# A change to a kernel

A Trainium2 kernel in raw Bass. Each change is traced through the code before it is run; then its result is given, and at the end why.

## The inputs

From the reference program:

~~~python
D_MODEL = 1024
BATCH = 1
SEQ = 512
DEPTH = 2
DEC_BATCH = 8
DEC_SEQ = 1
PAST_LEN = 4096
PAGE_SIZE = 128
R_HEADS = 4
R_DK = 128
R_DV = 128
G_HEADS = 4
G_EXP = 128
G_DV = 128
M_INNER = 2 * D_MODEL
M_HEADS = 4
M_DH = M_INNER // M_HEADS
M_CONV = 4
QKV_BLOCK = 4
D_FF = 2816
CHUNK = 64
EPS = 1e-6
ROPE_BASE = 10000.0
N_EVEN = (DEPTH + 1) // 2
N_ODD = DEPTH // 2
EVEN_IN = 2 * R_HEADS * (R_DK + R_DV) + 2 * G_HEADS * (G_EXP + G_DV)
EVEN_OUT = R_HEADS * R_DV + G_HEADS * G_DV
kernel_name = 'hybrid_retention_hgrn2_mlstm_macaron_step'
~~~

The reference program's inputs, by name, type and shape:

~~~text
x_prompt: float32 [1, 512, 1024]
x_sample: float32 [8, 1, 1024]
state_ret: float32 [8, 1, 4, 128, 128]
state_hgrn: float32 [8, 1, 4, 128, 128]
state_mlstm_C: float32 [8, 1, 4, 512, 512]
state_mlstm_n: float32 [8, 1, 4, 512]
state_mlstm_m: float32 [8, 1, 4]
state_mlstm_conv: float32 [8, 1, 3, 2048]
norm_g: float32 [2, 3, 1024]
final_norm_g: float32 [1024]
ffn_w_gate: float32 [2, 2, 1024, 2816]
ffn_w_up: float32 [2, 2, 1024, 2816]
ffn_w_down: float32 [2, 2, 2816, 1024]
ev_w_in: float32 [1, 1024, 4096]
ev_w_out: float32 [1, 1024, 1024]
ret_norm_g: float32 [1, 4, 128]
hg_norm_g: float32 [1, 4, 128]
hg_lb_logits: float32 [3, 512]
ml_w_in: float32 [1, 1024, 4096]
ml_conv_w: float32 [1, 4, 2048]
ml_conv_b: float32 [1, 2048]
ml_w_q: float32 [1, 512, 4, 4]
ml_w_k: float32 [1, 512, 4, 4]
ml_w_v: float32 [1, 512, 4, 4]
ml_w_ig: float32 [1, 6144, 4]
ml_b_ig: float32 [1, 4]
ml_w_fg: float32 [1, 6144, 4]
ml_b_fg: float32 [1, 4]
ml_norm_g: float32 [1, 4, 512]
ml_skip: float32 [1, 2048]
ml_w_down: float32 [1, 2048, 1024]
~~~

## The kernel

This version passes the check below. Parts that the changes do not touch are left out, as marked.

~~~python
import math
from contextlib import ExitStack
import numpy as np
import concourse.bass as bass
from concourse import mybir
F32 = mybir.dt.float32
F32R = mybir.dt.float32r
U32 = mybir.dt.uint32
ALU = mybir.AluOpType
ACT = mybir.ActivationFunctionType
AX = mybir.AxisListType
P = 128
# ... lines 13 to 24 left out
KM = MI // P
DH = MI // NH
PAST = 4096
EPS = 1e-6
# ... lines 29 to 34 left out
V1_ROWS = 76
V_CW, V_CB, V_MG, V_SK = 0, 64, 80, 96
V2_ROWS = 112
C_ID, C_CAUS, C_BD, C_SEL, C_EYE = 0, 128, 256, 288, 800
C_PERS = C_EYE + NS * NS
# ... lines 40 to 45 left out
def shape_tables():
    pers = np.zeros((P, C_PERS), np.float32)
    pers[:, C_ID:C_ID + P] = np.eye(P)
    s, t = np.arange(P)[:, None], np.arange(P)[None, :]
    pers[:, C_CAUS:C_CAUS + P] = np.where(t >= s, 0.0, -BIG)
    pers[:, C_BD:C_BD + 32] = (np.arange(P)[:, None] // 4 == np.arange(32)[None, :])
    for h in range(NH):
        for r in (0, 64, 96):
            pers[r + h, C_SEL + h * P:C_SEL + (h + 1) * P] = 1.0
    pers[:, C_EYE:C_EYE + NS * NS] = np.eye(NS).reshape(1, -1)
    ev = np.zeros((P, E_COLS), np.float32)
    half = 64
    inv = np.float32(10000.0) ** (-np.arange(half, dtype=np.float32) / np.float32(half))
    pos = np.concatenate([np.arange(TP), np.full(NS, PAST)]).astype(np.float32)
    ang = (pos[:, None] * inv[None, :]).astype(np.float32)
    cos, sin = np.cos(ang).T, np.sin(ang).T
    ev[:, E_COS:E_COS + T] = np.concatenate([cos, cos])
    ev[:, E_SIN:E_SIN + T] = np.concatenate([-sin, sin])
    ss, tt = np.arange(P)[:, None], np.arange(TP)[None, :]
    for h in range(NH):
        lg = math.log(1.0 - 2.0 ** (-5.0 - h))
        ev[:, E_D + h * TP:E_D + (h + 1) * TP] = np.where(tt >= ss, np.exp(lg * np.maximum(tt - ss, 0)), 0.0)
        for c in range(NC):
            ev[:, E_KDEC + c * NH + h] = np.exp(lg * (TP - 1 - c * P - np.arange(P)))
    for n, b in enumerate(LEVELS + [0]):
        if b:
            m = (s // (2 * b) == t // (2 * b)) & (s % (2 * b) < b) & (t % (2 * b) >= b)
        else:
            m = s == t
        ev[:, E_MASK + n * P:E_MASK + (n + 1) * P] = m
    ev[:, E_RESET:E_RESET + TP] = (np.arange(TP) % P != 0)[None]
    return pers, ev
def hybrid_trunk(nc, a, o):
    ctx = ExitStack()
    with ctx:
        sems = {}
        CARRY = {"o_qk": ("g_s", 32), "o_qke": ("g_cp", 32), "o_tok": ("g_le", 28), "o_tke": ("g_ee", 28), "o_e": ("g_lv", 28),
                 "o_s": ("g_x", 8), "o_p": ("g_b", 8), "o_num": ("g_qk", 8), "o_h": ("e_rot", 8), "o_sq": ("g_o", 4),
                 "o_ss": ("g_ss", 4), "o_sd": ("g_sd", 4), "o_v": ("g_nm", 4), "o_y": ("hn_y", 8), "o_yh": ("hn_hi", 8),
                 "o_yl": ("hn_lo", 8), "o_c": ("r_s", 16), "o_n": ("g_z", 4), "o_bd": ("g_tr", 4), "o_dm": ("g_vt", 4),
                 "o_nm": ("g_u", 4), "o_row": ("g_pv", 4), "c_qk": ("r_p", 16), "c_out": ("r_tr", 4), "o_pn": ("r_kd", 4),
                 "o_ds": ("r_vt", 4), "o_den": ("r_pv", 4), "o_gu": ("r_o", 4), "o_ab": ("r_st", 4), "o_vc": ("r_ss", 4),
                 "c_q": ("r_sd", 4), "o_ne": ("es_o", 2), "c_fa": ("es_k", 2), "s_row": ("es_q", 2), "o_sa": ("st_q", 16), "o_ks": ("g_k", 4),
                 "o_dg": ("g_f", 4), "u_dec": ("e_kv", 16), "u_new": ("e_new", 16),
                 "y_sent": ("ld_x", 80), "y_half": ("x_tr", 8),
                 "gt_mm": ("vec_tr", 1), "gt_g8": ("lb_exp", 1), "gt_fg": ("e_tr", 2), "gt_f": ("es_v", 2), "gt_l": ("es_ve", 2),
                 "gt_c": ("es_sd", 2), "gt_cc": ("es_ss", 2), "conv_tr": ("es_y", 2), "rec": ("es_hi", 2), "var": ("es_lo", 2),
                 "n_tr": ("cbuf_tr", 1), "n_out": ("cbuf", 1), "y_tr": ("r_g", 4), "y_out": ("e_af", 12), "r_rc": ("ones", 1), "r_bc": ("ld_pers", 16)}
        def S(name):
            name = CARRY[name][0] if name in CARRY else name
            if name not in sems:
                sems[name] = ctx.enter_context(nc.semaphore("s_" + name))
            return sems[name]
        def reach(name, n):
            return S(name), n + (CARRY[name][1] if name in CARRY else 0)
        def ld_count(u, j, elsewhere):
            return 8 * (u - elsewhere - j % 2) + 16
        base = (nc.sbuf_base + 63) // 64 * 64
        avail = nc.sbuf_usable_end - base
        cur = [0]
        def place(name, shape, dt=F32, at=None):
            size = (int(np.prod(shape[1:])) * 4 + 31) // 32 * 32
            offset = cur[0] if at is None else at
            if at is None:
                cur[0] += size
            assert offset + size <= avail, (name, offset + size, avail)
            return nc.alloc_sbuf_tensor_at("m_" + name, list(shape), dt, offset=base + offset)
        x = place("x", [P, KD, T])
        pers = place("pers", [P, C_PERS])
        vec1 = place("vec1", [P, V1_ROWS + 1])
        eps_n = vec1[:, V1_ROWS:V1_ROWS + 1]
        vec2 = place("vec2", [P, V2_ROWS])
        ones = place("ones", [P, P])
        lbv = place("lbv", [P, 8, NH])
        acc_at = cur[0]
        acc = place("acc", [P, T])
        rstd = place("rstd", [P, T])
        tmp = [place(f"tmp{i}", [P, T]) for i in range(4)]
        w_at = cur[0]
        w_raw = place("w_raw", [P, 2, KU * P])
        w_hi = place("w_hi", [P, 2, KU * P], F32R)
        w_lo = place("w_lo", [P, 2, KU * P], F32R)
        w_end = cur[0]
        n_at = cur[0]
        n_hi = place("n_hi", [P, KD, T], F32R)
        n_lo = place("n_lo", [P, KD, T], F32R)
        n_end = cur[0]
        h_at = cur[0]
        h_hi = place("h_hi", [P, KF, T], F32R)
        h_lo = place("h_lo", [P, KF, T], F32R)
        h_end = cur[0]
        NT = KD // 2
        cur[0] = n_at
# ... lines 139 to 163 left out
        v_stage = place("v_stage", [P, 2, P], at=s_at + 4 * NT * P * 4)
# ... lines 165 to 209 left out
        cbuf = place("cbuf", [P, KM, NS * 3])
# ... lines 211 to 264 left out
        vb = [place("vb0", [P, DH], at=h_end + UR * DH * 4)[:, :], pers[:, C_SEL:C_SEL + DH]]
# ... lines 266 to 277 left out
        ps = ctx.enter_context(nc.psum_tensor("ps", [P, 8, 512], F32))
# ... lines 279 to 287 left out
        ident = pers[:, C_ID:C_ID + P]
# ... lines 289 to 293 left out
        def shaped(u):
            return S("e_af"), len([w for w in range(u + 1) if EV[w][0] in (4, 5, 7)])
# ... lines 296 to 362 left out
        def _(sp):
# ... lines 364 to 372 left out
            for r0, src, i in rows:
                sp.dma_start(v_stage[r0:r0 + src.shape[0], i, :], src).then_inc(S("ld_vec"), 16)
# ... lines 375 to 424 left out
                             wv[:, (j % 2) * kt:(j % 2 + 1) * kt, bass.ds((2 * i + j // 2) * P, P)], kt)
                        if with_update:
                            update(first_unit[name] + 4 * i + j)
                if with_update:
                    for i in range(KD // 2):
                        body(i)
                else:
                    with nc.sync.Fori(0, KD // 2) as i:
                        body(i)
            def columns(name, w, n):
                with nc.sync.Fori(0, n // 4) as i:
                    for j in range(4):
                        load(first_unit[name] + 4 * i + j, j % 2, tile_cols(w, 4 * i + j), KD)
            def state_blocks(ms):
                for m in ms:
                    if m >= 4:
                        sp.wait_ge(S("st_q"), m - 3)
                    src = a["state_hgrn" if m < NS else "state_ret"][m % NS, 0]
                    sp.dma_start(e_ring[:, m % 4], src.rearrange("h k v -> k h v")).then_inc(S(f"u_slot{m % 4}"), 16)
            def raw_load(b, wg, wu):
                q, c, i, f = BLOCKS[b]
                if q == 0 and c == 0 and i < 2:
                    sp.wait_ge(S("w_lo"), (6, 4)[raw_set(b)])
                elif c == 0 and i == 0:
                    sp.wait_ge(S("w_lo"), PLAIN_END[q])
                elif c == 0 and i == 1:
                    sp.wait_ge(S("f_tl"), NT * (q + 1))
                elif c and i == 1:
                    sp.wait_ge(S("w_lo"), DN[q] + KD)
                else:
                    sp.wait_ge(S("f_sum2"), raw_before(b) + 1)
                    sp.wait_ge(S("f_lo"), lot(raw_before(b), A_LOT))
                for m, w in enumerate((wu, wg)):
                    for e in range(2):
                        at = (2 * m + e) * NT * P
                        sp.dma_start(raw_of[raw_set(b)][:, at:at + NT * P].rearrange("p (j n) -> p j n", j=NT),
                                     w.rearrange("(j e p) n -> p e j n", p=P, e=2)[:, e, :, f * P:(f + 1) * P]).then_inc(S(f"f_ld{raw_set(b)}"), 16)
            def ffn_s(q):
                wg, wu, wd = (a[k][q, 0] for k in ("ffn_w_gate", "ffn_w_up", "ffn_w_down"))
                wv = wd.rearrange("(k p) n -> p k n", p=P)
                for i in range(2 * NPS[q]):
                    src = tile_cols((wg, wu)[i % 2], i // 2)
                    if q:
# ... lines 468 to 474 stand in the diff
                            sp.wait_ge(S("w_lo"), i - 3)
                        load(i, i % 2, src, KD, True)
                for c in range(2):
                    for b in range(FIRST[q][c] + c, LAST[q][c] + 1):
                        raw_load(b, wg, wu)
                    sp.wait_ge(S("f_sum2"), LAST[q][c])
                    sp.wait_ge(S("f_lo"), lot(LAST[q][c] - 1, A_LOT))
                    for d in range(KD):
                        load(DN[q] + KD * c + d, d % 2, wv[:, c * FB:(c + 1) * FB, d * P:(d + 1) * P], FB, d < 2)
                        if c == 0 and d == 1:
                            raw_load(FIRST[q][1], wg, wu)
            ffn_s(0)
            for u, (g, h) in enumerate(EV):
                load(first_unit["in_e"] + u, u % 2, tile_cols(a["ev_w_in"][0], 4 * g + h), KD)
                state_blocks({6: (0, 1, 2, 3), 17: (4, 5), 19: (6, 7), 21: (8, 9), 23: (10, 11), 31: (12, 13)}[u]
                             if u in (6, 17, 19, 21, 23, 31) else ())
            for d in range(KD):
                load(first_unit["out_e"] + d, d % 2, tile_cols(a["ev_w_out"][0], d), KD)
                if d == 1:
                    state_blocks((14, 15))
            ffn_plain()
            ffn_s(1)
            columns("in_o", a["ml_w_in"][0], 32)
            sp.wait_ge(S("w_mm"), first_unit["out_o"])
            sp.wait_ge(S("conv_sent"), 16 * 3)
            wd = a["ml_w_down"][0].rearrange("(k p) n -> p k n", p=P)
            def out_load(i):
                d, q = OUT_O[i]
                if i == 0:
                    sp.wait_ge(*reach("o_y", 4 * (NH - 1)))
                    sp.wait_ge(S("s_y"), NH - 1)
                if i >= OS:
                    sp.wait_ge(S("w_lo"), first_unit["out_o"] + i - OS + 1)
                sp.dma_start(o_raw[:, i % OS, :].rearrange("p (k c) -> p k c", k=4), wd[:, 4 * q:4 * q + 4, d * P:(d + 1) * P])                    .then_inc(S(f"ld_o{i % OS}"), 16)
            for n in range(NU):
                if n == NU - 12:
                    for i in range(OS):
                        out_load(i)
                if n >= CR:
                    sp.wait_ge(*multiplied(n - CR))
                sp.dma_start(c_ring[:, n % CR, :], a["state_mlstm_C"][c_block(n)]).then_inc(S(f"c_slot{n % CR}"), 16)
            for i in range(FIRST_O, len(OUT_O)):
                out_load(i)
# ... lines 518 to 531 left out
            for c in range(5):
                rows = P if c < NC else NS
                sp.wait_ge(*reach("y_out", c + 1))
# ... lines 535 to 541 left out
        def _(pool):
            nc.gpsimd.memset(ones[:, :], 1.0).then_inc(S("ones"), 1)
# ... lines 544 to 616 left out
            pool.wait_ge(S("cbuf"), 1)
# ... lines 618 to 624 left out
            def block_diag(h):
                if h:
                    pool.wait_ge(*reach("o_tok", 5 * h))
                for i in range(3):
                    ins = nc.gpsimd.tensor_tensor(bd[:, i, :, :].rearrange("p k (n o) -> p k n o", o=4),
                                                  w4[:, i, 4 * h:4 * h + 4, :].rearrange("p k (a o) -> p k a o", a=1).to_broadcast([P, 4, 32, 4]),
                                                  pers[:, C_BD:C_BD + 32].rearrange("p (a n b) -> p a n b", a=1, b=1).to_broadcast([P, 4, 32, 4]),
# ... lines 632 to 651 left out
            for h in range(NH):
# ... lines 653 to 657 left out
                nc.gpsimd.tensor_tensor(md4[:, :, :], negm_b.rearrange("p (c t) -> p c t", c=NC),
                                        pers[:, C_CAUS:C_CAUS + P].rearrange("p (a t) -> p a t", a=1).to_broadcast([P, NC, P]), ALU.add)\
# ... lines 660 to 664 left out
            pool.wait_ge(*reach("n_out", 2))
# ... lines 666 to 688 left out
        def _(act):
# ... lines 690 to 700 left out
            def norm_root(s, dst):
                act.wait_ge(S("ssq"), s + 1)
                act.wait_ge(S("lb_in"), 1)
                nc.scalar.activation(dst, pair(3), ACT.Sqrt, scale=1.0 / DM, bias=eps_n).then_inc(S("std"), 1)
            def n_high(s, k):
                act.wait_ge(S("x_add"), KD * s + k + 1)
                nc.scalar.activation(n_hi[:, k, :], x[:, k, :], ACT.Copy, scale=vec1[:, GAIN[s] + k:GAIN[s] + k + 1]).then_inc(S("xn_hi"), 1)
            def square(xs, d, dd):
                act.wait_ge(S("x_add"), KD * xs + d + 1)
                act.wait_ge(S("ones"), 1)
                nc.scalar.activation(tmp[2 + dd][:, :], x[:, d, :], ACT.Square)\
                    .then_inc(S("x_sq"), 1)
            def n_high_s(q, k):
                g = vec1[:, GAIN[NORM_S[q]] + k:GAIN[NORM_S[q]] + k + 1]
# ... lines 715 to 733 left out
            def token_parts(q, k):
                if k >= 4:
                    act.wait_ge(S("f_tl"), NT * q + k // 2 - 1)
                nc.scalar.activation(bs[q][k // 2 % 2][:, 2 * (k % 2):2 * (k % 2) + 2, :], two(x[:, k, :]), ACT.Copy,
                                     scale=vec1[:, GAIN[NORM_S[q]] + k:GAIN[NORM_S[q]] + k + 1]).then_inc(S("f_st"), 1)
# ... lines 739 to 815 left out
            def ffn_s(q):
                for c in range(2):
# ... lines 818 to 840 left out
                    for d in range(KD):
# ... lines 842 to 852 left out
                        if q and d == 5:
                            act.wait_ge(S("cbuf_tr"), 1)
                            nc.scalar.activation(cbuf[:, :, :], ps[:, 5, 0:KM * NS * 3].rearrange("p (k c) -> p k c", k=KM), ACT.Copy)\
                                .then_inc(S("cbuf"), 1)
# ... lines 857 to 868 left out
                        h_high(n)
                    u = u0 + 2 * FB
                    for d in range(KD):
                        hi(u + d + 1, d + 1, FB if d + 1 < KD else KD)
                        if c:
                            if d + 1 == KD:
                                hi(u + KD + 1, 1, KD)
                            n_high_s(1, d)
                            square(NORM_S[1], d, d % 2)
                            token_parts(1, d)
                            if d in (2, 4, 6):
                                token_high(1, d // 2 - 1)
            def up(n):
                u0, f0, s = first_unit[f"up{n}"], KF * n, NORM_OF[n]
                def body(i, last=False, first=False):
                    for c in range(2):
                        hi(u0 + 4 * i + 2 * c + 1, 2 * c + 1, KD)
                        if first and c == 0:
                            norm_root(s, by_rstd)
                            hi(u0 + 2, 2, KD)
                        act.wait_ge(S("g_r"), f0 + 2 * i + c + 1)
                        nc.scalar.activation(tmp[c][:, :], tmp[c][:, :], ACT.Silu).then_inc(S("silu"), 1)
                        if not first or c:
                            hi(u0 + 4 * i + 2 * c + 2, (2 * c + 2) % 4, KU if last and c == 1 else KD)
                        act.wait_ge(S("h_f"), f0 + 2 * i + c + 1)
                        nc.scalar.activation(h_hi[:, bass.ds(2 * i + c, 1), :].rearrange("p a t -> p (a t)"), tmp[2 + c][:, :],
                                             ACT.Copy).then_inc(S("h_hi"), 1)
                body(0, first=True)
                with nc.scalar.Fori(1, KF // 2 - 1) as i:
                    body(i)
                body(KF // 2 - 1, True)
            def down(name, kt, upd, next_kt):
                u0, xs = first_unit[name], X_STAGE[name]
                for j in range(upd * KD):
                    if j + 1 < upd * KD:
                        hi(u0 + j + 1, (j + 1) % 4, kt)
                    elif next_kt is not None:
                        hi(u0 + j + 1, 0, next_kt)
                    if (j + 1) % upd == 0:
                        d = j // upd
                        if next_kt is not None:
                            n_high(xs, d)
                        else:
# ... lines 912 to 923 stand in the diff
            for d in range(KD):
                n_high_s(0, d)
                if d == 0:
                    first_high(0)
                    first_high(1)
                else:
                    if d == 3:
                        first_high(2)
                    if d >= 3:
                        act.wait_ge(S("x_acc"), d - 1)
                    square(0, d - 1, (d - 1) % 2)
                    if d == 4:
                        first_high(3)
                    if d in (5, 6):
                        token_parts(0, d - 5)
            act.wait_ge(S("x_acc"), KD - 1)
            square(0, KD - 1, 1)
            token_parts(0, 2)
            token_parts(0, 3)
            first_tiles()
            ffn_s(0)
            act.wait_ge(S("lb_in"), 2)
            nc.scalar.activation(lbv[:, 4:7, :], lbv[:, 0:3, :], ACT.Exp).then_inc(S("lb_exp"), 1)
            u0 = first_unit["in_e"]
            def evict(u):
                g, h = EV[u]
                act.wait_ge(S("w_mm"), u0 + u + 1)
                src = pair(u % 2)
                n = 2 * h + (1 - g)
                if n >= 2:
                    act.wait_ge(S("e_rot"), n - 1)
                nc.scalar.activation(two((rq, rk)[g][:, h, :]), src, ACT.Copy)
                nc.scalar.activation(two(tmp[n % 2][0:64, :]), src[64:128], ACT.Copy)
                nc.scalar.activation(two(tmp[n % 2][64:128, :]), src[0:64], ACT.Copy).then_inc(S("e_ev"), 1)
            def shape(u):
                g, h = EV[u]
                if g == 5:
                    act.wait_ge(*evicted(u))
                    nc.scalar.activation(gk[:, h, :], gf[:, h, :], ACT.Sigmoid, scale=-1.0)
                    nc.scalar.activation(gf[:, h, :], gf[:, h, :], ACT.Sigmoid).then_inc(S("e_af"), 1)
                elif g == 4:
                    act.wait_ge(*evicted(u))
                    nc.scalar.activation(gq[:, h, :], gq[:, h, :], ACT.Silu).then_inc(S("e_af"), 1)
                elif g == 7:
                    act.wait_ge(*evicted(u))
                    nc.scalar.activation(gg(h), gg(h), ACT.Sigmoid).then_inc(S("e_af"), 1)
# ... lines 970 to 1013 left out
            for u in range(32):
# ... lines 1015 to 1029 left out
                if u == 29:
                    sample_values(0)
                    act.wait_ge(*evicted(27))
                    for h in range(NH):
                        nc.scalar.activation(rg[:, h, :], rg[:, h, :], ACT.Silu).then_inc(S("r_g"), 1)
# ... lines 1035 to 1280 left out
            act.wait_ge(*reach("n_tr", 1))
            nc.scalar.activation(npt[:, :], ps[0:NH * 4, 6, 0:P], ACT.Copy).then_inc(S("n_out"), 1)
            nc.scalar.activation(n_tok, ps[0:NS * NH, 7, :], ACT.Copy).then_inc(S("n_out"), 1)
# ... lines 1284 to 1302 left out
            for c in range(5):
                act.wait_ge(*reach("y_tr", c + 1))
                rows = P if c < NC else NS
                nc.scalar.activation(y_tok[0:rows, c, 0:512], ps[0:rows, y_bank(c), :], ACT.Copy, scale=y_scale[0:rows, c:c + 1]).then_inc(S("y_out"), 1)
        @block.vector
        def _(dve):
# ... lines 1309 to 1329 left out
            def n_low(s, k):
                dve.wait_ge(S("xn_hi"), KD * s + k + 1)
                v.scalar_tensor_tensor(n_lo[:, k, :], x[:, k, :], vec1[:, GAIN[s] + k:GAIN[s] + k + 1], n_hi[:, k, :].bitcast(F32),
                                       ALU.mult, ALU.subtract).then_inc(S("xn"), 1)
            def n_low_s(q, k):
                g = vec1[:, GAIN[NORM_S[q]] + k:GAIN[NORM_S[q]] + k + 1]
# ... lines 1336 to 1358 left out
            def lower_bounds():
                lg = vec1[:, V_LB:V_LB + 12].rearrange("p (l h) -> p l h", l=3)
# ... lines 1361 to 1364 left out
                last.then_inc(S("lb_in"), 1)
# ... lines 1366 to 1599 left out
                        hv = slice(h * P, (h + 1) * P)
                        last = v.scalar_tensor_tensor(u_ring[:, i, hv], u_ring[:, i, hv], sc, u_ring[:, 4 + i, hv], ALU.mult, ALU.add)
                    last.then_inc(S("e_new"), 1)
            def new_memory(u):
                for n in blocks_of(u):
                    m = n // 4
                    if n % 4 == 0:
                        dve.wait_ge(S(f"ld_vb{m % 2}"), 16 * (m // 2 + 1))
                    dve.wait_ge(*reach("u_dec", n + 1))
                    v.scalar_tensor_tensor(u_ring[:, n % UR, :], vb[m % 2], wks[:, m // NS, n % 4, m % NS:m % NS + 1],
                                           u_ring[:, n % UR, :], ALU.mult, ALU.add).then_inc(S("u_new"), 1)
            def down(name, kt, upd, next_kt, scale):
                u0, xs = first_unit[name], X_STAGE[name]
                f0 = 6 * KD
                acc_clear(xs)
                for j in range(upd * KD):
                    if j + 1 < upd * KD:
                        lo(u0 + j + 1, (j + 1) % 4, kt)
                    elif next_kt is not None:
                        lo(u0 + j + 1, 0, next_kt)
                    if name == "dn3":
                        new_memory(u0 + j + 1)
                    if name == "dn2" and j < 6:
                        gate_weights(j // 2, j % 2)
                    if (j + 1) % upd == 0:
                        d = j // upd
                        wide = tmp[d % 2]
                        dve.wait_ge(S("w_mm"), u0 + j + 1)
                        v.tensor_tensor(two(wide[:, :]), pair(d % 2), by_rstd, ALU.mult).then_inc(S("x_r"), 1)
                        dve.wait_ge(S("x_r"), f0 + d + 1)
                        v.scalar_tensor_tensor(x[:, d, :], wide[:, :], scale, x[:, d, :], ALU.mult, ALU.add).then_inc(S("x_add"), 1)
                        if next_kt is not None:
                            n_low(xs, d)
                        acc_add(xs, d, d % 2)
            def gate_weights(i, g):
                if i == 0 and g == 0:
                    dve.wait_ge(S("ld_w4"), 48)
                    dve.wait_ge(S("ld_gw"), 24 * 16)
                link(v.tensor_tensor(gwp[:, :, :, :], w4[:, i, :, :].rearrange("p k (o a) -> p k o a", a=1).to_broadcast([P, KM, 4, 4]),
                                     gwr[:, g, i, :, :, :], ALU.mult))
                if i == 1:
                    link(v.tensor_reduce(gw[:, 1, :, 4 * g:4 * g + 4], gwp[:, :, :, :].rearrange("p k o g -> p k g o"), AX.X, ALU.add))
# ... lines 1642 to 1656 stand in the diff
            first_low(1)
            x_copy(3)
            n_low_s(0, 1)
            n_low_s(0, 2)
            acc_add(0, 0, 0)
            x_copy(4)
            n_low_s(0, 3)
            acc_add(0, 1, 1)
            first_low(2)
            x_copy(5)
            n_low_s(0, 4)
            acc_add(0, 2, 0)
            first_low(3)
            acc_add(0, 3, 1)
            x_copy(6)
            n_low_s(0, 5)
            acc_add(0, 4, 0)
            x_copy(7)
            n_low_s(0, 6)
            acc_add(0, 5, 1)
            n_low_s(0, 7)
            acc_add(0, 6, 0)
            acc_add(0, 7, 1)
            first_tiles()
            ffn_s(0)
            dve.wait_ge(S("lb_exp"), 1)
            link(v.tensor_tensor(lbv[:, 7, :], lbv[:, 4, :], lbv[:, 5, :], ALU.add))
            link(v.tensor_tensor(lbv[:, 7, :], lbv[:, 7, :], lbv[:, 6, :], ALU.add))
            link(v.reciprocal(lbv[:, 7, :], lbv[:, 7, :]))
            link(v.tensor_tensor(lbv[:, 5, :], lbv[:, 5, :], lbv[:, 6, :], ALU.add))
            v.memset(eps, EPS)
            link(v.tensor_tensor(lbv[:, 3, :], lbv[:, 4, :], lbv[:, 7, :], ALU.mult))
            link(v.tensor_tensor(lbv[:, 4, :], lbv[:, 5, :], lbv[:, 7, :], ALU.mult))
            u0 = first_unit["in_e"]
            NL = len(LEVELS)
            def after(u):
                g, h = EV[u]
                if g < 2:
                    n = 2 * h + (1 - g)
                    dve.wait_ge(*evicted(u))
                    dst, s = (rq, rk)[g][:, h, :], (1.0, float(P) ** -0.5)[g]
                    sw = tmp[n % 2][:, :]
# ... lines 1699 to 1758 left out
            def hgrn_norm(p):
                dve.wait_ge(S("g_sd"), p + 1)
                link(v.reciprocal(sqb[:, :], sqb[:, :]))
                v.scalar_tensor_tensor(gi[:, p, 0:TP], gi[:, p, 0:TP], vec1[:, V_HG + p:V_HG + p + 1], sqb[:, :], ALU.mult, ALU.mult)\
# ... lines 1763 to 1804 left out
            def sample_out(r):
# ... lines 1806 to 1808 left out
                g = vec1[:, V_RET + NH * r:V_RET + NH * (r + 1)].rearrange("p (h a) -> p h a", a=1).to_broadcast([P, NH, NS])
# ... lines 1810 to 1870 left out
            def ret_norm(h):
                dve.wait_ge(*reach("r_bc", h + 1))
                link(v.scalar_tensor_tensor(rv[:, h, 0:TP], rv[:, h, 0:TP], vec1[:, V_RET + h:V_RET + h + 1], ps[:, 4 + h % 2, :], ALU.mult, ALU.mult))
            def ret_factor(h):
                dve.wait_ge(S("r_sd"), h + 1)
                v.reciprocal(r_col(h), r_col(h)).then_inc(S("r_rc"), 1)
            def gated(t):
                src, gate = ((rv, rg[:, t % NH, :]), (gi, gg(t % NH)))[t // NH]
                src = src[:, t % NH, 0:TP]
                if t // NH == 0:
                    dve.wait_ge(S("r_g"), t + 1)
# ... lines 1882 to 1946 left out
            dve.wait_ge(S("cbuf"), 1)
            def convolve(k):
# ... lines 1949 to 1952 left out
                w = lambda j: vec2[:, V_CW + j * KM + k:V_CW + j * KM + k + 1]
                link(v.tensor_scalar(y[:, :], xm[:, k, :], w(3), vec2[:, V_CB + k:V_CB + k + 1], ALU.mult, ALU.add))
                for j in (2, 1, 0):
                    back = 3 - j
                    v.scalar_tensor_tensor(y[:, TP:T], cbuf[:, k, j:NS * 3:3], w(j), y[:, TP:T], ALU.mult, ALU.add)
# ... lines 1958 to 1962 left out
            for u in range(32):
# ... lines 1964 to 1969 left out
                if u == KM + 2:
                    v.tensor_reduce(gsel, ident.rearrange("p (g r) -> p r g", g=4)[:, 0:2 * NH, :], AX.X, ALU.add)
# ... lines 1972 to 1981 left out
                if u == KM + 8:
# ... lines 1983 to 1986 left out
                    link(v.tensor_tensor_scan(bb, ones[0:NH, 0:1].to_broadcast([NH, TP]), lf4[:, 0:TP], 0.0, ALU.mult, ALU.add))
# ... lines 1988 to 2009 left out
            def variance(h):
                dve.wait_ge(*reach("o_ss", h + 1))
                v.tensor_scalar(rstd[:, 0:TP], ps[:, 6, :], 1.0 / DH, EPS, ALU.mult, ALU.add).then_inc(S("o_v"), 1)
            def y_full(k):
# ... lines 2014 to 2016 left out
                link(v.scalar_tensor_tensor(t, xm[:, k, 0:TP], vec2[:, V_MG + k:V_MG + k + 1], rstd[:, 0:TP], ALU.mult, ALU.mult))
                link(v.scalar_tensor_tensor(t, xc[:, k, 0:TP], vec2[:, V_SK + k:V_SK + k + 1], t, ALU.mult, ALU.add))
# ... lines 2019 to 2032 left out
            def sample_divisor(h):
# ... lines 2034 to 2042 left out
                v.tensor_tensor(dg[:, :].rearrange("p (g r) -> p r g", g=4)[:, 0:2, :], ident[0:NS, 0:NS].rearrange("p (i g) -> p i g", i=2),
# ... lines 2044 to 2048 left out
            def sample_variance(h):
                dve.wait_ge(S("s_sq"), h + 1)
                v.tensor_scalar(s8[:, 4:5], s8[:, 4:5], 1.0 / DH, EPS, ALU.mult, ALU.add).then_inc(S("s_var"), 1)
# ... lines 2052 to 2055 left out
            def sample_y(h):
                ks = slice(4 * h, 4 * h + 4)
                by = lambda ap: ap.rearrange("p k (i g) -> p k i g", g=4)
                of = lambda c: vec2[:, c + 4 * h:c + 4 * h + 4].rearrange("p (k a b) -> p k a b", a=1, b=1).to_broadcast([P, 4, 2, 4])
# ... lines 2060 to 2189 left out
            v.tensor_scalar(y_scale[:, 0:NC], ps[:, 0, 0:NC], 1.0 / DM, EPS, ALU.mult, ALU.add)
            v.tensor_scalar(y_scale[0:NS, NC:NC + 1], ps[0:NS, 0, NC:NC + 1], 1.0 / DM, EPS, ALU.mult, ALU.add).then_inc(S("var"), 1)
# ... lines 2192 to 2194 left out
            for c in range(5):
                dve.wait_ge(*reach("y_tr", c + 1))
                rows = P if c < NC else NS
                v.tensor_scalar(y_tok[0:rows, c, 512:1024], ps[0:rows, y_bank(c) + 1, :], y_scale[0:rows, c:c + 1], None, ALU.mult).then_inc(S("y_half"), 1)
        @block.tensor
        def _(pe):
            mm = nc.tensor.matmul
            def three(u, j, kt, k0, rhs_hi, rhs_lo, out, start, stop, ready=None, count=None):
                pe.wait_ge(S("w_lo"), u + 1)
                for k in range(kt):
                    if ready is not None:
                        pe.wait_ge(S(ready), count + k0 + k + 1)
                    c = slice(k * P, (k + 1) * P)
                    for n, (w, r) in enumerate(((w_hi, rhs_hi), (w_hi, rhs_lo), (w_lo, rhs_hi))):
                        for t in range(2):
                            last = mm(out[:, t, :], w[:, j % 2, c], r[:, k0 + k, t * HT:(t + 1) * HT],
                                      start=start and k == 0 and n == 0, stop=stop and k == kt - 1 and n == 2)
                last.then_inc(S("w_mm"), 1)
            def norm_sums(s):
                pe.wait_ge(S("x_acc"), (KD + 1) * (s + 1))
                for t in range(2):
                    last = mm(pair(3)[:, t, :], ones[:, :], acc[:, t * HT:(t + 1) * HT], start=True, stop=True)
                last.then_inc(S("ssq"), 1)
            def first_units(name, s, last_pairs):
                u0 = first_unit[name]
                if s:
                    pe.wait_ge(S("x_add"), KD * s + last_pairs)
                    three(u0, 0, KD, 0, n_hi, n_lo, pair(0), True, True, "xn", KD * s)
                    norm_sums(s)
                    three(u0 + 1, 1, KD, 0, n_hi, n_lo, pair(1), True, True)
                three(u0 + 2, 2, KD, 0, n_hi, n_lo, pair(2), True, True)
                pe.wait_ge(S("std"), s + 1)
                three(u0 + 3, 3, KD, 0, n_hi, n_lo, pair(3), True, True)
            def up(n, s):
                u0 = first_unit[f"up{n}"]
                first_units(f"up{n}", s, 5 if s in (0, 5) else 7)
                with nc.tensor.Fori(1, KF // 2) as i:
                    for j in range(4):
                        three(u0 + 4 * i + j, j, KD, 0, n_hi, n_lo, pair(j), True, True)
            def down(name, kt, upd, hi, lo, ready, count):
                n = upd * KD // 4
                with nc.tensor.Fori(0, n) as i:
                    for j in range(4):
                        three(first_unit[name] + 4 * i + j, j, kt, (j % upd) * kt, hi, lo, pair(j // upd), j % upd == 0,
# ... lines 2239 to 2251 stand in the diff
                    nc.tensor.transpose(x_slot(d)[:, c * P:(c + 1) * P], x_tok[:, c, d * P:(d + 1) * P], ident)
                nc.tensor.transpose(x_slot(d)[:, TP:T], x_tok[0:NS, NC, d * P:(d + 1) * P], ident[0:NS, 0:NS]).then_inc(S("x_tr"), 1)
            def plain(u, k):
                c = slice(k * P, (k + 1) * P)
                high, low = (early_hi, early_lo) if u in (2, 3) else (w_hi, w_lo)
                for n, (w, i) in enumerate(((high, 0), (high, 1), (low, 0))):
                    for t in range(2):
                        if k % 2 == 0 and t == 1:
                            r = (b12_hi, b12_lo)[i][:, k // 2, :]
                        else:
                            r = (s_hi, s_lo)[i][:, k // 2, k % 2 + t, :]
                        last = mm(pair(u % 4)[:, t, :], w[:, u % 2, c], r, start=k == 0 and n == 0, stop=k == KD - 1 and n == 2)
# ... lines 2264 to 2269 stand in the diff
                pe.wait_ge(S("xn"), k + 1)
                for u in range(2):
                    if k == 0:
                        pe.wait_ge(S("w_lo"), u + 1)
                    last = plain(u, k)
                    if k == KD - 1:
                        last.then_inc(S("w_mm"), 1)
            norm_sums(0)
            for u in range(2, 2 * NPS[0]):
                pe.wait_ge(S("w_lo"), u + 1)
                if u == 3:
                    pe.wait_ge(S("std"), 1)
                if u >= 4:
                    pe.wait_ge(S(("g_r", "h_f")[u % 2]), u // 2 - 1)
                for k in range(KD):
                    last = plain(u, k)
                last.then_inc(S("w_mm"), 1)
            def sums(b, bank, w, at, i, start, stop):
                for j in range(NT):
                    c = slice(at + j * P, at + (j + 1) * P)
                    for n, (l, r) in enumerate(((w[0], s_hi), (w[0], s_lo), (w[1], s_hi))):
                        last = mm(sbank(b, bank), l[:, c], r[:, j, i, :], start=start and j == 0 and n == 0, stop=stop and j == NT - 1 and n == 2,
                                  skip_group_check=True)
                last.then_inc(S("f_mm"), 1)
            w_lot = lambda i: (w_hi[:, i, :], w_lo[:, i, :])
            def P1(b):
                q, c, i, f = BLOCKS[b]
                pe.wait_ge(S("f_lo"), lot(b, A_LOT))
                pe.wait_ge(S("h_f"), F0[q] + f - 1)
                if c and i < 2:
                    pe.wait_ge(S("x_r"), X_R[q] + KD - 2 + 2 * i)
                sums(b, X_, a_lot[a_slot(b)], NT * P, 0, True, True)
            def P2(b):
                sums(b, X_, a_lot[a_slot(b)], 2 * NT * P, 1, False, True)
            def P3(b):
                sums(b, Z_, w_lot(1), NT * P, 2, False, True)
            def P4(b):
                pe.wait_ge(S("f_t"), b + 1)
                sums(b, Y_, a_lot[a_slot(b)], 0, 6, False, True)
            def P5(b):
                pe.wait_ge(S("f_lo"), lot(b, B_LOT))
                q = BLOCKS[b][0]
# ... lines 2312 to 2323 left out
            def ffn_s(q):
                for c in range(2):
# ... lines 2326 to 2342 left out
                    for d in range(KD):
# ... lines 2344 to 2347 left out
                        if q and c and d == 4:
                            pe.wait_ge(S("ld_conv"), 16)
                            for k in range(KM):
                                last = nc.tensor.transpose(ps[:, 5, k * NS * 3:(k + 1) * NS * 3], c_stage[:, k * P:(k + 1) * P], ident[0:NS * 3, 0:NS * 3])
                            last.then_inc(S("cbuf_tr"), 1)
# ... lines 2353 to 2380 left out
            def hgrn_columns(h):
# ... lines 2382 to 2384 left out
                for c in range(NC):
                    nc.tensor.transpose(ps[:, 4, c * P:(c + 1) * P], gi[:, h, c * P:(c + 1) * P], ident)
                for c in range(NC):
                    last = nc.tensor.transpose(ps[:, 5, c * P:(c + 1) * P], e_y[:, c * P:(c + 1) * P], ident)
# ... lines 2389 to 2420 left out
            def hgrn(h, k):
# ... lines 2422 to 2426 left out
                if k == 1:
# ... lines 2428 to 2431 left out
                    if h:
                        pe.wait_ge(S("g_o"), h)
                        mm(ps[:, 7, :], ones[:, :], sqb[:, :], start=True, stop=True).then_inc(S("g_ss"), 1)
# ... lines 2435 to 2437 left out
            def sample_values(r):
# ... lines 2439 to 2443 left out
                for h in range(NH):
                    last = nc.tensor.transpose(ps[0:NS, 6, h * P:(h + 1) * P], src[:, h, TP:T], ident)
                last.then_inc(S("es_v"), 1)
            def sample_keys(r):
                pe.wait_ge(S("es_q"), 2 - r)
                mm(ps[:, 0, QK + r * 32:QK + r * 32 + 32], ones[:, :], qks[:, r].rearrange("p h b -> p (h b)"), start=True, stop=True)\
# ... lines 2450 to 2457 left out
            def sample_squares(r):
                pe.wait_ge(S("es_o"), 2 - r)
                mm(ps[:, 0, SS + r * 32:SS + r * 32 + 32], ones[:, :], qs[:, r].rearrange("p h b -> p (h b)"), start=True, stop=True)\
                    .then_inc(S("es_ss"), 1)
            def ret_columns(h):
# ... lines 2463 to 2467 left out
                for c in range(NC):
                    nc.tensor.transpose(ps[:, 4, c * P:(c + 1) * P], rk[:, h, c * P:(c + 1) * P], ident)
                for c in range(NC):
                    last = nc.tensor.transpose(ps[:, 5, c * P:(c + 1) * P], rv[:, h, c * P:(c + 1) * P], ident)
# ... lines 2472 to 2506 left out
            def ret_squares(h):
                pe.wait_ge(S("r_o"), h + 1)
                for c in range(NC):
                    last = mm(ps[:, 6 + h % 2, c:c + 1], r_sqb[h % 2][:, c * P:(c + 1) * P], ones[:, 0:1], start=True, stop=True)
                last.then_inc(S("r_ss"), 1)
            def ret_spread(h):
                pe.wait_ge(*reach("r_rc", h + 1))
                for c in range(NC):
                    last = mm(ps[:, 4 + h % 2, c * P:(c + 1) * P], r_col(h)[:, c:c + 1].to_broadcast([P, P]), ident, start=True, stop=True)
                last.then_inc(S("r_bc"), 1)
# ... lines 2517 to 2620 left out
            for k in range(4):
                nc.tensor.transpose(ps[:, 0, k * 32:(k + 1) * 32], n_tok[:, k * P:(k + 1) * P], ident[32:64, 32:64])
            for c in range(NC):
                nc.tensor.transpose(ps[:, 1, c * NH:(c + 1) * NH], gi4[:, c * P:(c + 1) * P], ident[0:NH, 0:NH])
            sel = lambda h, r=0: pers[r:r + NH, C_SEL + h * P:C_SEL + (h + 1) * P]
# ... lines 2626 to 2629 left out
            for i in range(4):
                pe.wait_ge(S("o_ev"), 31 + i // 2)
                for j in range(4):
                    last = nc.tensor.transpose(ps[0:11, 4 + i, j * P:(j + 1) * P], xm[:, 4 * i + j, TP - 3:T], ident)
                last.then_inc(S("conv_tr"), 1)
            pe.wait_ge(*reach("gt_cc", 1))
            def gather(h, half):
                pe.wait_ge(*reach("c_qk", 3 * (NS * h + 4 * half + 4)))
                for g in range(4):
                    last = mm(ps[32 * g:32 * g + 2, 7, :], pers[:, C_EYE + half * NS:C_EYE + half * NS + 2], qc[g], start=False, stop=half == 1)
# ... lines 2640 to 2645 left out
            def sample_columns(h):
                pe.wait_ge(*reach("s_row", h + 1))
                for j in range(4):
                    last = nc.tensor.transpose(ps[:, 6, j * P:(j + 1) * P], h8[:, j * P:(j + 1) * P], ident)
                last.then_inc(S("s_col"), 1)
            def square_sum(h):
                pe.wait_ge(*reach("o_sa", 3 * (h + 1)))
                pe.wait_ge(*reach("o_ne", h + 1))
                mm(ps[:, 6, :], ones[:, :], tmp[0][:, 0:TP], start=True, stop=True).then_inc(S("o_ss"), 1)
            for h in range(NH):
# ... lines 2656 to 2671 left out
                for c in range(5):
# ... lines 2673 to 2676 left out
                    for j in range(4):
                        js = slice(j * P, (j + 1) * P)
                        if c < NC:
                            nc.tensor.transpose(ps[:, 2 * (c % 2), js], mk[:, j, cols], ident)
# ... lines 2681 to 2697 left out
                for k in range(4):
                    last = mm(ps[:, 3, 0:2 * NS], ones[:, :], pnk[:, k, :], start=k == 0, stop=k == 3)
# ... lines 2700 to 2717 left out
                for v in range(-1, 4):
                    at = 0
                    if v == -1:
                        mm(ps[:, 5, :], sel(h, 64), exp_m, start=True, stop=True).then_inc(S("o_gu"), 1)
                        for c in range(NC):
                            last = mm(ps[:, 4, c * P:TP], ones[:, :], m_p[:, at:at + TP - c * P], start=c == 0, stop=c == NC - 1)
# ... lines 2724 to 2741 left out
                for k in range(4):
                    last = mm(ps[:, 6, k:k + 1], k_tok[:, 0, k * P:(k + 1) * P], ones[:, 0:1], start=True, stop=True)
                last.then_inc(S("o_n"), 1)
            def out_unit(i):
# ... lines 2746 to 2751 left out
                if i == 9:
                    pe.wait_ge(*reach("n_out", 2))
# ... lines 2754 to 2780 left out
            nc.tensor.transpose(ps[0:NH * 4, 6, 0:P], npo[:, :], ident)
            for k in range(4):
                last = nc.tensor.transpose(ps[0:32, 7, k * P:(k + 1) * P], nt[:, k, :], ident)
            last.then_inc(S("n_tr"), 1)
# ... lines 2785 to 2788 left out
            def y_rows(c, ds):
                rows = P if c < NC else NS
                for d in ds:
                    last = nc.tensor.transpose(ps[0:rows, y_bank(c) + d // 4, d % 4 * P:(d % 4 + 1) * P], z[:, d, c * P:c * P + rows], ident)
                if KD - 1 in ds:
                    last.then_inc(S("y_tr"), 1)
# ... lines 2795 to 2798 left out
            for c in range(5):
                rows = P if c < NC else NS
                last = mm(ps[0:rows, 0, c:c + 1], acc[:, c * P:c * P + rows], ones[:, 0:1], start=True, stop=True)
# ... lines 2802 to 2808 left out
            pe.wait_ge(*reach("y_out", 1))
# ... lines 2810 to 2815 left out
def kernel(**inputs):
# ... lines 2817 to 2819 left out
    tables = dict(zip(("c_pers", "c_even"), shape_tables()))
# ... lines 2821 to 2830 left out
~~~

## The check

Each version is built for the chip and then run in the instruction-level simulator with its race detector on. The run must end, and the outputs must be finite and agree with the reference within bounds. A version can fail by a data race, a semaphore race, a deadlock, NaN or inf, wrong values, a read of memory that it has not written, or a refusal by the build. The simulator fills memory that was never written with NaN and refuses most reads of bytes that still belong to an earlier tile. The race detector takes semaphore waits and drains, with what follows from them, as order. Queue order serves between TensorE's matmuls and transposes, except in the row-tile case below; on another engine it does not order a compute instruction's write after an earlier compute instruction's read, whatever the distance. It also counts as data races, when nothing orders them, two engines on one PSUM bank and 32-partition quadrant, reads included; two matmuls from different row tiles of one tiling mode into one bank and quadrant; and two Pool instructions in which different Q7 cores both read or both write the same 16 partitions, the cores being counted from each operand's start partition. A wait on an engine's compute instruction covers its earlier compute instructions. Most reads of SBUF or PSUM bytes last written under another tensor's name are refused, padding included.

## Change 1, to the kernel above

~~~diff
--- before.py
+++ after.py
@@ -468,7 +468,7 @@
                         load(first_unit["up2"] + i, i, src, KD)
                     elif i in (2, 3):
                         if i == 2:
-                            sp.wait_ge(S("ld_x2"), 5 * 16)
+                            sp.wait_ge(S("ld_x2"), 6 * 16)
                         sp.dma_start(raw_b[:, (i - 2) * DM:(i - 1) * DM].rearrange("p (k c) -> p k c", k=KD), src).then_inc(S("f_ld1"), 16)
                     else:
                         if i >= 4:
@@ -912,12 +912,13 @@
                             act.wait_ge(S("x_add"), KD * xs + d + 1)
                             nc.scalar.activation(z[:, d, :], x[:, d, :], ACT.Copy, scale=vec1[:, GAIN[xs] + d:GAIN[xs] + d + 1]).then_inc(S("xn_hi"), 1)
                         square(xs, d, d % 2)
-            act.dma_start(pers[:, :], a["c_pers"]).then_inc(S("ld_pers"), 16)
+            act.dma_start(pers[:, 0:P], a["c_pers"][:, 0:P]).then_inc(S("ld_pers"), 16)
             for half, name in enumerate(("ld_x", "ld_x2")):
                 cols = slice(half * DM // 2, (half + 1) * DM // 2)
                 for c in range(NC):
                     act.dma_start(x_tok[:, c, cols], a["x_prompt"][0, c * P:(c + 1) * P, cols]).then_inc(S(name), 16)
                 act.dma_start(x_tok[0:NS, NC, cols], a["x_sample"][:, 0, cols]).then_inc(S(name), 16)
+            act.dma_start(pers[:, P:], a["c_pers"][:, P:]).then_inc(S("ld_x2"), 16)
             act.wait_ge(S("ones"), 1)
             nc.scalar.activation(tmp[0][:, 0:1], ones[:, 0:1], ACT.Copy)
             act.wait_ge(S("lb_in"), 1)
@@ -1642,15 +1643,15 @@
                     link(v.tensor_tensor(gw[:, 0, :, 4 * g:4 * g + 4], gw[:, 0, :, 4 * g:4 * g + 4], gw[:, 1, :, 4 * g:4 * g + 4], ALU.add))
                 else:
                     link(v.tensor_reduce(gw[:, i // 2, :, 4 * g:4 * g + 4], gwp[:, :, :, :].rearrange("p k o g -> p k g o"), AX.X, ALU.add))
-            dve.wait_ge(S("vec_tr"), 1)
-            v.tensor_copy(vec1[:, 0:V1_ROWS], ps[:, 0, 0:V1_ROWS])
-            v.tensor_copy(vec2[:, :], ps[:, 1, 0:V2_ROWS])
-            v.memset(eps_n, EPS).then_inc(S("lb_in"), 1)
             def x_copy(d):
                 dve.wait_ge(S("x_tr"), d + 1)
                 v.tensor_copy(x[:, d, :], x_slot(d)[:, 0:T]).then_inc(S("x_add"), 1)
             x_copy(0)
             x_copy(1)
+            dve.wait_ge(S("vec_tr"), 1)
+            v.tensor_copy(vec1[:, 0:V1_ROWS], ps[:, 0, 0:V1_ROWS])
+            v.tensor_copy(vec2[:, :], ps[:, 1, 0:V2_ROWS])
+            v.memset(eps_n, EPS).then_inc(S("lb_in"), 1)
             n_low_s(0, 0)
             first_low(0)
             x_copy(2)
@@ -2239,13 +2240,10 @@
                               j % upd == upd - 1, ready if j < upd else None, count)
             pe.wait_ge(S("ones"), 1)
             pe.wait_ge(S("ld_pers"), 16)
-            pe.wait_ge(S("ld_vec"), 9 * 16)
-            nc.tensor.transpose(ps[:, 0, 0:V1_ROWS], v_stage[0:V1_ROWS, 0, :], ident[0:V1_ROWS, 0:V1_ROWS])
-            nc.tensor.transpose(ps[:, 1, 0:V2_ROWS], v_stage[0:V2_ROWS, 1, :], ident[0:V2_ROWS, 0:V2_ROWS]).then_inc(S("vec_tr"), 1)
             pe.wait_ge(S("ld_x"), 5 * 16)
             def x_columns(d):
                 if d == KD // 2:
-                    pe.wait_ge(S("ld_x2"), 5 * 16)
+                    pe.wait_ge(S("ld_x2"), 6 * 16)
                 if d >= 2:
                     pe.wait_ge(S("x_add"), d - 1)
                 for c in range(NC):
@@ -2264,6 +2262,10 @@
                 return last
             for d in range(4):
                 x_columns(d)
+                if d == 1:
+                    pe.wait_ge(S("ld_vec"), 9 * 16)
+                    nc.tensor.transpose(ps[:, 0, 0:V1_ROWS], v_stage[0:V1_ROWS, 0, :], ident[0:V1_ROWS, 0:V1_ROWS])
+                    nc.tensor.transpose(ps[:, 1, 0:V2_ROWS], v_stage[0:V2_ROWS, 1, :], ident[0:V2_ROWS, 0:V2_ROWS]).then_inc(S("vec_tr"), 1)
             for k in range(KD):
                 if 4 <= k + 3 < KD:
                     x_columns(k + 3)
~~~

### Trace

1. The hunks in order.
- SP: the wait before the first `raw_b` load goes from `ld_x2` 80 to 96.
- ACT: the single `pers` load becomes `pers[:, 0:P]` on `ld_pers`, and `pers[:, P:]` is issued last and counted on `ld_x2`.
- DVE: the `vec_tr` wait, the copies to `vec1` and `vec2` from PSUM banks 0 and 1, and the `eps_n` memset with `lb_in` move behind `x_copy(0)` and `x_copy(1)`.
- PE: the `ld_vec` wait and the two vector transposes leave the front. The `ld_x2` wait in `x_columns` becomes 96.
- PE: the wait and transposes reappear after `x_columns(1)`.

2. DMA counts. ACT issues one load on `ld_pers` (16). The loop gives `ld_x` 4 + 1 = 5 loads, 80, and `ld_x2` 5 loads plus the new one, 6 * 16 = 96. The PE waits are 16, 80 and 96, and SP waits for 96. Each is the full sum, so no mixture of partial completions from six DMAs can meet one. A leftover wait for 80 on `ld_x2` would be a semaphore race, but both printed waits are changed. Whether a left-out line holds another cannot be seen.

3. Carried counts. `"r_bc": ("ld_pers", 16)` starts at 16, and `ld_pers` still ends its first life at 16. `"y_sent": ("ld_x", 80)` is likewise untouched. `ld_x2` is nobody's base in the printed `CARRY`, so its rise to 96 shifts no later target.

4. Split ranges. `C_ID` is 0 and `C_CAUS` is 128, so `pers[:, 0:P]` is exactly `ident`. The second part covers columns 128 to 863 (`C_PERS` = 800 + 64). Together they fill the tensor with no overlap, and both sides have shape [128, 736] for the second. Both are plain fp32 copies issued from ACT with a contiguous last dimension, which is legal there.

5. Does anything read columns from 128 up before the second load lands? The early PE work, `x_columns` and the vector transposes, takes `ident` slices only, the largest being [128, 128]. PE meets 96 on `ld_x2` at `x_columns(4)`, issued in the k loop at k = 1. `block_diag` on Pool reads `C_BD` after `pool.wait_ge(S("cbuf"), 1)`. ACT raises `cbuf` after `cbuf_tr`, which PE raises in `ffn_s(1)`, long after its 96 wait. `sel`, `C_EYE` and `C_CAUS` reads lie in the odd layer, behind the same chain. `vb[1]` overwrites `C_SEL` only for the late memory update. Pool lines 544 to 616 are left out and are not guessed at. The printed readers are ordered.

6. Could the start deadlock? PE: `ones`, `ld_pers`, `ld_x`, then `x_columns(0)` and `(1)`, which have no `x_add` wait as `if d >= 2` is false. It then waits `ld_vec` 144, from SP loads at the head of its stream, and raises `vec_tr` to 1. `x_columns(2)` waits `x_add` 1 and `x_columns(3)` waits 2. DVE does `x_copy(0)` at `x_tr` 1 and `x_copy(1)` at `x_tr` 2, giving `x_add` 2 before it waits `vec_tr`. Neither needs anything later from the other. DVE then raises `lb_in`, ACT passes `act.wait_ge(S("lb_in"), 1)` and starts `n_high_s(0, 0)` and `first_high(0)`, which feed DVE's `n_low_s(0, 0)` and `first_low(0)`. `x_copy(2)` needs `x_tr` 3, whose wait was `x_add` 1, already met. For a middle trip, `x_columns(4)` needs `x_add` 3, from `x_copy(2)`. For the last, `x_columns(7)` needs 6, from `x_copy(5)`; these relations did not move. SP's 96 depends on ACT issuing six DMAs before ACT's first wait, and the second pers load does stand before `act.wait_ge(S("ones"), 1)`.

7. Is there a PSUM conflict at banks 0 and 1? Formerly `x_add` at 1 also meant that the vector copies were done; now it does not. So PE may write `x_slot(2)` and `x_slot(3)` while DVE reads banks 0 and 1. The definition of `x_slot` is left out. The waits at `d >= 2` for `x_add` d - 1 free the slot of d - 2, the mark of two slots. In the k loop, `x_columns(4)` to `(7)` write while units 0 and 1 accumulate in `pair(0)` and `pair(1)`, which leaves banks 4 to 7 for the slots. Also, the old code wrote `x_slot(0)` and `(1)` with nothing holding off DVE's vector reads, so those are outside banks 0 and 1. If d % 2 selects the slot, nothing meets.

8. Then the first matmul into `pair(0)`. It is held by `pe.wait_ge(S("xn"), k + 1)` with k = 0. That increment comes from DVE's `n_low_s(0, 0)`, which stands behind both vector copies in DVE order. A wait on that instruction covers the earlier ones, so the overwrite of banks 0 and 1 comes after their reads.

9. `v_stage` lies inside the `s_at` region and is now read later by PE. Who may write there sooner? ACT's writes of normalised tokens follow its `lb_in` wait, and `lb_in` follows `vec_tr`. DVE's only work moved in front is `x_copy`, which writes `x`, placed at offset 0 and disjoint. SP's early loads had no wait on `vec_tr` before, so their relation to `v_stage` did not depend on the moved transposes. Pool's early writes are unseen.

10. Same-engine reads on DVE: the Trainium skill's page on VectorE perf modes warns that a DRAIN does not make a read-after-write safe. `n_low_s(0, 0)` now follows the `vec1` copies closely. Its body is partly left out, but it subtracts ACT's high part, as `n_low` does behind `xn_hi`. ACT produced that part after `lb_in` at 1, so a wait on it carries the copies and the memset too. `x[:, 0, :]` was copied before the memset, so `lb_in` covers it as well. Readers of `vec2` come much later.

11. Vector transposes: v_stage rows 0:76 against `ident[0:76, 0:76]`, and 0:112 against 112, outputs within one bank each. The operands are unchanged, and `ident` has landed by the 16 wait.

12. Weighing. No printed line shows a fault. The riskiest new access is PE's `x_columns(2)` beside DVE's reads of banks 0 and 1; it is closed if the slots lie in banks 4 to 7, which step 7 infers from the two-slot `x_add` wait and from `pair(0)` and `pair(1)` being in use in the k loop. The next is a late `pers` reader, closed by the 96 wait on PE. The remaining doubt rests on left-out waits on `ld_x2` or `ld_pers`. The forecast is a pass.

Verdict before the run: it passes the check (chance of passing: 86 in 100).

### Result

The version passed the check. It also gave the right result on a Trainium2 chip.

## Why change 1 passed

A near version failed with a semaphore race:

~~~text
SemaphoreRace: Activation (I-2699) increments semaphore 186:s_ld_pers from 16 to 32 and is not ordered after PE (I-10246)'s wait for it >= 16, which can be met by Activation (I-2688) (incremented it to 16) and also by this update: on hardware the wait may pass after either.
~~~

From that version to this one:

~~~diff
--- before.py
+++ after.py
@@ -91,5 +91,5 @@
                  "gt_mm": ("vec_tr", 1), "gt_g8": ("lb_exp", 1), "gt_fg": ("e_tr", 2), "gt_f": ("es_v", 2), "gt_l": ("es_ve", 2),
                  "gt_c": ("es_sd", 2), "gt_cc": ("es_ss", 2), "conv_tr": ("es_y", 2), "rec": ("es_hi", 2), "var": ("es_lo", 2),
-                 "n_tr": ("cbuf_tr", 1), "n_out": ("cbuf", 1), "y_tr": ("r_g", 4), "y_out": ("e_af", 12), "r_rc": ("ones", 1), "r_bc": ("ld_pers", 32)}
+                 "n_tr": ("cbuf_tr", 1), "n_out": ("cbuf", 1), "y_tr": ("r_g", 4), "y_out": ("e_af", 12), "r_rc": ("ones", 1), "r_bc": ("ld_pers", 16)}
         def S(name):
             name = CARRY[name][0] if name in CARRY else name
@@ -469,5 +469,5 @@
                     elif i in (2, 3):
                         if i == 2:
-                            sp.wait_ge(S("ld_x2"), 5 * 16)
+                            sp.wait_ge(S("ld_x2"), 6 * 16)
                         sp.dma_start(raw_b[:, (i - 2) * DM:(i - 1) * DM].rearrange("p (k c) -> p k c", k=KD), src).then_inc(S("f_ld1"), 16)
                     else:
@@ -919,5 +919,5 @@
                     act.dma_start(x_tok[:, c, cols], a["x_prompt"][0, c * P:(c + 1) * P, cols]).then_inc(S(name), 16)
                 act.dma_start(x_tok[0:NS, NC, cols], a["x_sample"][:, 0, cols]).then_inc(S(name), 16)
-            act.dma_start(pers[:, P:], a["c_pers"][:, P:]).then_inc(S("ld_pers"), 16)
+            act.dma_start(pers[:, P:], a["c_pers"][:, P:]).then_inc(S("ld_x2"), 16)
             act.wait_ge(S("ones"), 1)
             nc.scalar.activation(tmp[0][:, 0:1], ones[:, 0:1], ACT.Copy)
@@ -2244,5 +2244,5 @@
             def x_columns(d):
                 if d == KD // 2:
-                    pe.wait_ge(S("ld_x2"), 5 * 16)
+                    pe.wait_ge(S("ld_x2"), 6 * 16)
                 if d >= 2:
                     pe.wait_ge(S("x_add"), d - 1)
~~~

The easiest place to break was the count that carries the second part of the table. The message gives the rule: a wait is racy if an increment ordered neither after it nor after the increments it counts can also meet it.

In the near version `act.dma_start(pers[:, P:], ...)` raised `ld_pers` from 16 to 32, while PE waited only for 16. Activation (I-2688) and (I-2699) could each have met PE (I-10246)'s wait, so passing it did not prove that `ident` had landed. The skill page on DMA gives the hardware side: two DMAs in flight on one semaphore can fill its count early.

Here `ld_pers` has one load, so `pe.wait_ge(S("ld_pers"), 16)` takes its full count. The second part joins five loads on `ld_x2`, and both printed waits ask for `6 * 16`, the full sum. The carried base of `r_bc` returns to 16 with it.

That 96 on PE also stands before later table readers: `block_diag` reads `C_BD` after `cbuf`, which follows `cbuf_tr`, which PE raises well after `x_columns(4)`.

The moved vector copies stay safe as well. PE's first matmul into `pair(0)` waits for `xn`, which likely comes from `n_low_s(0, 0)`, behind the DVE reads of banks 0 and 1. ACT takes its gains only after `lb_in`.

The trace in hindsight. Step 2 decided it, with step 3: one load and 16 on `ld_pers`, six loads and 96 on `ld_x2`, the carried base of 16 kept. The recount agrees: 736 columns from 128 to 863, `x_columns(4)` at k = 1 needing `x_add` 3, `x_columns(7)` needing 6. Step 7 inferred the slots' banks because `x_slot` is left out. Step 8 took the `xn` increment from `n_low_s`, whose body is partly left out, and steps 2, 5 and 9 left unseen waits, Pool lines and the writers of `v_stage` open. The simulator pass settles these doubts for the checker: no race, deadlock or bank conflict arose. The separate chip run gave the right result, which shows no more than that run.

To carry over. When one load is split in two, check that each semaphore's first wait asks for the full sum of every load on it, save those ordered after that wait or after the loads it counts, and that waits and carried bases on that semaphore move with the added increment.
